# A change to a kernel

A Trainium2 kernel in Tile. Each change is traced through the code before it is run; then its result is given, and at the end why.

## The inputs

From the reference program:

~~~python
D_MODEL = 2048
BATCH = 1
SEQ = 256
DEPTH = 1
CHUNK = 64
N_META = 16
Q_BLOCK = 128
EPS = 1e-6
D_SSM = D_MODEL // 2
SSM_GROUP = 16
N_SSM_GROUPS = D_SSM // SSM_GROUP
SSM_STATE = 64
DT_MIN = 1e-3
DT_MAX = 1e-1
MLA_HEADS = 8
QK_NOPE = 128
QK_ROPE = 64
V_HEAD = 128
Q_LORA = 512
KV_LORA = 256
D_ATTN = MLA_HEADS * V_HEAD
ROPE_BASE = 10000.0
D_MIX = D_SSM + D_ATTN
D_IN = D_SSM + Q_LORA + KV_LORA + QK_ROPE
D_FF = 5504
CONV_W = 3
kernel_name = "hybrid_s5_mla_convffn_block"
_first_inputs = setup_inputs
_narrow_inputs = setup_inputs
~~~

The reference program's inputs, by name, type and shape:

~~~text
x: float32 [1, 256, 2048]
meta_tokens: float32 [16, 2048]
mix_norm: float32 [1, 2048]
w_in: float32 [1, 2048, 1856]
lam_re: float32 [1, 64, 64]
lam_im: float32 [1, 64, 64]
log_dt: float32 [1, 64]
b_re: float32 [1, 64, 64, 16]
b_im: float32 [1, 64, 64, 16]
c_re: float32 [1, 64, 16, 64]
c_im: float32 [1, 64, 16, 64]
d_skip: float32 [1, 1024]
w_glu: float32 [1, 1024, 1024]
b_glu: float32 [1, 1024]
q_a_norm: float32 [1, 512]
w_q_b: float32 [1, 512, 1536]
kv_a_norm: float32 [1, 256]
w_kv_b: float32 [1, 256, 2048]
out_norm_ssm: float32 [1, 1024]
out_norm_attn: float32 [1, 1024]
w_out: float32 [1, 2048, 2048]
ffn_norm: float32 [1, 2048]
w_up: float32 [1, 2048, 11008]
conv_w: float32 [1, 3, 5504]
conv_b: float32 [1, 5504]
w_down: float32 [1, 5504, 2048]
final_norm: float32 [2048]
~~~

## The kernel

This version passes the check below. Parts that the changes do not touch are left out, as marked.

~~~python
import math
import numpy as np
import concourse.bass as bass
import concourse.tile as tile
from concourse import mybir
from concourse.masks import make_identity
F32 = mybir.dt.float32
F32R = mybir.dt.float32r
BF16 = mybir.dt.bfloat16
I32 = mybir.dt.int32
AF = mybir.ActivationFunctionType
ALU = mybir.AluOpType
AX = mybir.AxisListType
PSUM = bass.MemoryType.PSUM
P = 128
RAW_BUFS = 4
SPLIT_BUFS = 3
D = 2048
KT = D // P
SEQ = 256
META = 16
L = SEQ + META
T0 = META - 2
TG = L - T0
DS = 1024
ST = DS // P
QL = 512
KVL = 256
H = 8
NOPE = 128
ROPE = 64
VH = 128
FF = 5504
FT = FF // P
EPS = 1e-6
SCALE = 1.0 / math.sqrt(NOPE + ROPE)
NEG = -1.0e30
G = 64
C = 16
NQ = G // 2
Q = 4
NJ = L // Q
VEC = {}
# ... lines 44 to 48 left out
NV = _o
TWO_PI_A = 6.28125
TWO_PI_B = float((np.array([2 * math.pi - TWO_PI_A], np.float32).view(np.uint32) & np.uint32(0xFFFFF000)).view(np.float32)[0])
TWO_PI_C = float(np.float32(2 * math.pi - TWO_PI_A - TWO_PI_B))
MAGIC = 12582912.0
LN2_A = 0.693359375
LN2_B = math.log(2.0) - LN2_A
CB = 8
class Stream:
    def __init__(self, nc, pool, src):
        self.nc, self.pool, self.src = nc, pool, src
        self.total = src.shape[0]
        self.loaded, self.split, self.left, self.n, self.first = [], [], [], 0, True
        self.done, self.half = 0, 28
    def load(self):
        n = self.n
        self.n += 1
        raw = self.pool.tile([P, CB, P], F32, name=f"raw{n}", tag="raw", bufs=RAW_BUFS)
        for i in range(2 if n == 0 else 1):
            part = slice(4 * i, 4 * i + 4) if n == 0 else slice(0, CB)
            dma = self.nc.sync.dma_start(out=raw[:, part].rearrange("p a b -> p (a b)"),
                                         in_=self.src[n][:, part.start * P:part.stop * P])
            self.last = dma.ins
        self.loaded.append(raw)
    def ahead(self, n):
        nc = self.nc
        while len(self.split) < n:
# ... lines 76 to 80 left out
            wh = self.pool.tile([P, CB, P], F32R, name="wh", tag="wh", bufs=SPLIT_BUFS)
            wl = self.pool.tile([P, CB, P], F32R, name="wl", tag="wl", bufs=SPLIT_BUFS)
# ... lines 83 to 97 left out
    def chunk(self):
        self.ahead(1)
        self.done += 1
        return self.split.pop(0)
    def blocks(self, n):
        k = 0
        while k < n:
            if not self.left:
                wh, wl = self.chunk()
                self.left = [(wh[:, i], wl[:, i]) for i in range(CB)]
                self.ahead(self.look)
            m = min(len(self.left), n - k)
            part, self.left = self.left[:m], self.left[m:]
            yield k, part
            k += m
            self.tick(0.33 * m)
    def gemm(self, ps, xs, start=True, stop=True):
        pe, n = self.nc.tensor, len(xs)
        for k, part in self.blocks(n):
            for i, (wh, wl) in enumerate(part):
                xh, xl = xs[k + i]
                pe.matmul(ps, lhsT=wh, rhs=xh, start=start and k + i == 0, stop=False)
                pe.matmul(ps, lhsT=wh, rhs=xl, start=False, stop=False)
            for i, (wh, wl) in enumerate(part):
                pe.matmul(ps, lhsT=wl, rhs=xs[k + i][0], start=False, stop=stop and k + i == n - 1)
    def gemm_half(self, ps, xs):
        pe = self.nc.tensor
        assert self.done == self.half and not self.left
        both = self.chunk()
        self.ahead(self.look)
        for k, x in enumerate(xs):
            for i, x_ in enumerate(x):
                pe.matmul(ps, lhsT=both[k // CB][:, k % CB], rhs=x_,
                          start=k + i == 0, stop=k + i == len(xs))
            self.tick(0.23)
    def gemm_wide(self, ps, xs):
        pe, n = self.nc.tensor, len(xs)
        def heads(k, part):
            for i, (wh, wl) in enumerate(part):
                pe.matmul(ps, lhsT=wh, rhs=xs[k + i], start=k + i == 0, stop=k + i == n - 1)
        def tails(k, part):
            for i, (wh, wl) in enumerate(part):
                pe.matmul(ps[:, 0], lhsT=wl, rhs=xs[k + i][:, 0], start=False, stop=False)
        for k, part in self.blocks(n):
            for f in (heads, tails) if k == 0 else (tails, heads):
                f(k, part)
def body(tc, nc, A, out, dbg=None):
    from contextlib import ExitStack, nullcontext
    v, s, pe, gp = nc.vector, nc.scalar, nc.tensor, nc.gpsimd
    def dump(name, ap):
        if dbg and name in dbg:
            nc.sync.dma_start(out=dbg[name], in_=ap)
    with ExitStack() as top:
        const = top.enter_context(tc.tile_pool(name="const", bufs=1))
        wpool = top.enter_context(tc.tile_pool(name="wpool", bufs=1))
        pmm = top.enter_context(tc.tile_pool(name="pmm", bufs=1, space=PSUM))
        W = Stream(nc, wpool, A["w_stream"])
        def ps_mm(name):
            return pmm.tile([P, 512], F32, name=name, tag="mm", bufs=2)
        def ps_ax(name, tag="sc"):
            return pmm.tile([P, 512], F32, name=name, tag=tag, bufs=2)
        vec = const.tile([P, NV], F32, name="vec")
        hT = const.tile([P, KT, L], F32, name="hT")
        prm = const.tile([P, 3, NQ], F32, name="prm")
        Bp = const.tile([P, 2, NQ, C], F32, name="Bp", tag="Bp")
        Cp = const.tile([P, 2, NQ, C], F32, name="Cp")
        dsk = const.tile([P, NQ], F32, name="dsk")
        rot = const.tile([P, 2, L], F32, name="rot")
        own = const.tile([32, 2], F32, name="own")
        def load(dst, src):
            nc.sync.dma_start(out=dst, in_=src)
        def load_h(k0, k1):
            load(hT[:, k0:k1, :], A["hT"][:, k0:k1, :])
# ... lines 171 to 182 left out
        W.load()
        def col(name, k):
            o = VEC[name] + k
            return vec[:, o:o + 1]
        ones = const.tile([P, P], F32, name="ones")
        v.memset(ones, 1.0)
        wm = ps_ax("warm")
        for _ in range(11):
            pe.matmul(wm[:, 0:P], lhsT=ones, rhs=ones, start=True, stop=True)
        ident = const.tile([P, P], F32, name="ident")
        make_identity(nc, ident)
        mq = const.tile([1, P], BF16, name="mq")
        gp.memset(mq, 0.0)
        gp.memset(mq[:, 0:64], 1.0)
        mneg = const.tile([1, 64], BF16, name="mneg")
        gp.memset(mneg, NEG)
        chains = []
        def tick(us):
            for c in list(chains):
                c[1] -= us
                while c[1] <= 0 and c in chains:
                    more = next(c[0], None)
                    if more is None:
                        chains.remove(c)
                    else:
                        c[1] += more
        def start(chain, us=0.0):
            chains.append([chain, us])
        def drain():
            while chains:
                tick(1.0)
        W.tick, W.look = tick, 0
        def rstd_cols(acc, n, width, nt, name, by_root=False):
# ... lines 216 to 220 left out
            def tiny(i, dt=F32):
                return const.tile([P, 4], dt, name=f"{i}_{name}", tag=f"rs_{i}", bufs=2)[0:nt, 0:nb]
# ... lines 223 to 238 left out
        def rstd(acc, n, width, nt, name, got, wait=5.0, urgent=False):
            r = const.tile([P, L], F32, name=f"r_{name}", tag="rs_r", bufs=2)[:, :width]
            got.append(r)
            with tc.high_priority() if urgent else nullcontext():
                y = rstd_cols(acc, n, width, nt, name)
            yield wait
            with tc.high_priority() if urgent else nullcontext():
                ps = ps_ax(f"pb_{name}")
                for b in range(width // nt):
                    pe.matmul(ps[:, b * nt:(b + 1) * nt], lhsT=y[:, b:b + 1].to_broadcast([nt, P]),
                              rhs=ident[0:nt, 0:nt], start=True, stop=True)
                s.copy(out=r, in_=ps[:, :width])
        def preload(func, after):
            d = const.tile([1, 1], F32, name="tbl", tag="tbl")
            s.activation(out=d, in_=after, func=func)
        def square_add(acc, x, width, first, eng=v):
            sq = const.tile([P, L], F32, name="sq", tag="sq", bufs=2)[:, :width]
            s.activation(out=acc if first else sq, in_=x, func=AF.Square)
            if not first:
                eng.tensor_tensor(out=acc, in0=acc, in1=sq, op=ALU.add)
        MUL, ADD, SUB = ALU.mult, ALU.add, ALU.subtract
        def tt(o, a, b, op):
            v.tensor_tensor(out=o, in0=a, in1=b, op=op)
        mix = top.enter_context(ExitStack())
        s5x = ExitStack()
        s5 = s5x.enter_context(tc.tile_pool(name="s5", bufs=1))
        att = mix.enter_context(tc.tile_pool(name="att", bufs=1, side="right"))
        hgx = ExitStack()
        hgp = hgx.enter_context(tc.tile_pool(name="hg", bufs=1, side="right"))
        hgh = hgp.tile([P, KT, L], F32R, name="hgh")
        hgl = hgp.tile([P, KT, L], F32R, name="hgl")
        u = s5.tile([P, ST, L], F32, name="u", tag="u_nat")
        u4 = s5.tile([P, NQ, NJ], F32, name="u4", tag="u4")
        acc = const.tile([P, L], F32, name="ss_h", tag="ss", bufs=2)
# ... lines 273 to 285 left out
        got = []
        start(rstd(acc, D, L, 68, "h", got, 10.0, True), 4.0)
        def z_tile(m, ps):
            c0 = T0 if 8 <= m < 12 else 0
            (W.gemm if m < 14 else W.gemm_half)(ps[:, :L - c0],
                                                [(hgh[:, k, c0:], hgl[:, k, c0:]) for k in range(KT)])
            return ps
        first.append(z_tile(4, ps_ax("pz4", "py")))
        for t_, src in ((Bp, "ssm_b"), (Cp, "ssm_c")):
# ... lines 295 to 300 left out
        load(own, A["own"])
        drain()
        r0 = got[0]
        def small(name):
            return s5.tile([P, NQ], F32, name=name)
        def exp_exact(o, x, tag):
# ... lines 307 to 316 left out
            ki = s5.tile([P, NQ], I32, name=f"ki{tag}")
# ... lines 318 to 325 left out
        n_, sn, cs = small("n_"), small("sn"), small("cs")
        v.tensor_scalar(out=n_, in0=ai, scalar1=1.0 / (2 * math.pi), scalar2=MAGIC, op0=MUL, op1=ADD)
        v.tensor_scalar(out=n_, in0=n_, scalar1=MAGIC, scalar2=None, op0=SUB)
        for c_ in (TWO_PI_A, TWO_PI_B, TWO_PI_C):
# ... lines 330 to 337 left out
        pw = s5.tile([P, 2, NQ, 5], F32, name="pw")
# ... lines 339 to 353 left out
        A4, A8, A16 = (s5.tile([P, 2, 2, NQ], F32, name=n) for n in ("A4", "A8", "A16"))
        gp.tensor_copy(out=A4[:, 0, 0], in_=pw[:, 0, :, 4])
        gp.tensor_copy(out=A4[:, 1, 0], in_=pw[:, 1, :, 4])
# ... lines 357 to 382 left out
        Bb = s5.tile([P, 2, NQ, C], F32, name="Bb")
        t1 = s5.tile([P, NQ, C], F32, name="t1", tag="T0")
# ... lines 385 to 393 left out
        dump("Bb", Bb)
        dump("pw", pw)
        Xs = [s5.tile([P, 4, 2, 4, 2, C], F32, name=f"X{i}", tag=f"xy{3 * i}") for i in range(2)]
        for X in Xs:
            gp.memset(X[0:64, :, :, :, 1, :], 0.0)
            gp.memset(X[64:128, :, :, :, 0, :], 0.0)
        S = s5.tile([P, NJ, 2, NQ], F32, name="S", tag="S")
        lins = [s5.tile([P, 2, 4, P], F32, name=f"lin{i}", tag=f"xy{i + 1}") for i in range(2)]
        def gtt(o, a, b, op):
            gp.tensor_tensor(out=o, in0=a, in1=b, op=op)
        def products(a, bb, qs, n, mul=gtt):
            ar_, ai_ = (x.unsqueeze(3).to_broadcast([P, 4, n, C]) for x in a)
            br_, bi_ = (bb[:, c_, qs].unsqueeze(2).to_broadcast([P, 4, n, C]) for c_ in range(2))
            w_ = "U" if mul is tt else "T"
            T = [s5.tile([P, 4, n, C], F32, name=w_, tag=f"{w_}{i}") for i in range(4)]
            mul(T[0], br_, ar_, MUL)
            mul(T[1], bi_, ai_, MUL)
            mul(T[2], br_, ai_, MUL)
            mul(T[3], bi_, ar_, MUL)
            return T
        def ssm_spread(t0, n):
            for qd in range(4):
                for i in range(4):
                    src = u[32 * qd:32 * qd + 32, t0:t0 + n, i:L:Q]
                    dst = u4[32 * i:32 * i + 32, 4 * t0 + qd:4 * (t0 + n):4, :]
                    if (qd + i) % 2:
                        v.tensor_copy(out=dst, in_=src)
                    else:
                        s.copy(out=dst, in_=src)
        def ssm_in(b):
            qs = slice(4 * b, 4 * b + 4)
            f, X = (tt if b % 2 else gtt), Xs[b % 2]
            T = products([pw[:, c_, qs, 3::-1] for c_ in range(2)], Bb, qs, 4, f)
            for g2 in range(2):
                h_ = slice(64 * g2, 64 * g2 + 64)
                f(X[h_, :, 0, :, g2, :], T[0][h_], T[1][h_], SUB)
                f(X[h_, :, 1, :, g2, :], T[2][h_], T[3][h_], ADD)
            lin = lins[b % 2]
            for c_ in range(2):
                pt = ps_ax(f"ptx{b}_{c_}", "pt")
                for q in range(4):
                    pe.transpose(pt[:, q * P:(q + 1) * P], X[:, q, c_].rearrange("p i g c -> p (i g c)"), ident)
                s.copy(out=lin[:, c_].rearrange("p q n -> p (q n)"), in_=pt)
            for c_ in range(2):
                ps = ps_ax(f"psin{b}_{c_}", "py")
                for q in range(4):
                    pe.matmul(ps[:, q * NJ:(q + 1) * NJ], lhsT=lin[:, c_, q, :], rhs=u4[:, 4 * b + q, :],
                              start=True, stop=True)
                s.copy(out=S[:, :, c_, qs].rearrange("p j q -> p q j"),
                       in_=ps[:, :4 * NJ].rearrange("p (q j) -> p q j", q=4))
            R = s5.tile([P, 2, NJ // 2, 2, 4], F32, name="R", tag=f"Yd{b % 2}")
            for step, a_ in ((2, A4), (4, A8)):
                n = NJ // step
                T = [R[:, r, :n] for r in range(2)]
                to = S[:, step - 1::step, :, qs]
                for r in range(2):
                    f(T[r], S[:, step // 2 - 1::step, :, qs],
                      a_[:, r, :, qs].unsqueeze(1).to_broadcast([P, n, 2, 4]), MUL)
                f(to, to, T[0], ADD)
                f(to, to, T[1][:, :, ::-1], ADD)
        def rotate(dst, src, c0, w_):
            sw = att.tile([P, L], F32, name="sw", tag="sw", bufs=2)[:, :w_]
            for blk in range(4):
                a_, b_ = 32 * blk, 32 * (blk ^ 1)
                s.copy(out=sw[b_:b_ + 32], in_=src[a_:a_ + 32])
            tt(sw, sw, rot[:, 1, c0:c0 + w_], MUL)
            tt(dst, src, rot[:, 0, c0:c0 + w_], MUL)
            tt(dst, dst, sw, ADD)
        def norm_split(acc, src, n, width, feat, gname, hi, lo, tag, pace=0.0):
            got = []
            yield from rstd(acc, feat, width, 68 if width == L else 86, tag, got)
            r_ = got[0]
            for k in range(n):
                with tc.issue_after(W.last_lo) if pace else nullcontext():
                    v.scalar_tensor_tensor(out=src[:, k], in0=src[:, k], scalar=col(gname, k), in1=r_,
                                           op0=MUL, op1=MUL)
                s.copy(out=hi[:, k], in_=src[:, k])
                tt(lo[:, k], src[:, k], hi[:, k].bitcast(F32), SUB)
                if pace:
                    yield pace
        def new_acc(tag, width):
            return const.tile([P, L], F32, name=f"ss_{tag}", tag="ss", bufs=2)[:, :width]
        W.look = SPLIT_BUFS - 1
        qa = att.tile([P, 4, TG], F32, name="qa", tag="qa")
        kva = att.tile([P, 2, L], F32, name="kva", tag="kva")
        kr = att.tile([P, L], F32, name="kr")
        qahl = att.tile([P, 2, 4, TG], F32R, name="qahl", tag="yb")
        qah, qal = qahl[:, 0], qahl[:, 1]
        kvhl = att.tile([P, 2, 2, L], F32R, name="kvhl", tag="kvhl")
        kvh, kvl = kvhl[:, 0], kvhl[:, 1]
        for m in range(15):
# ... lines 485 to 488 left out
            tt(dst, ps[:, :w_], r0[:, c0:], MUL)
            if m == 14:
                sw = att.tile([P, L], F32, name="sw", tag="sw", bufs=2)
# ... lines 492 to 503 left out
            if m in (3, 5, 7):
                ssm_spread(*{3: (0, 4), 5: (4, 2), 7: (6, 2)}[m])
            for b in {6: (0,), 7: (1, 2), 8: (3, 4), 9: (5, 6), 10: (7,)}.get(m, ()):
                ssm_in(b)
        dump("u", u)
        dump("qa", qa)
        dump("kva", kva)
        dump("S", S)
        hgx.close()
        late = mix.enter_context(tc.tile_pool(name="late", bufs=1, side="right", reuse_waits="tile"))
        krt = late.tile([P, L], F32, name="krt", tag="p_", bufs=2)
        rotate(krt, kr, 0, L)
        krr = att.tile([P, 2, L], F32, name="krr", tag="kva")
# ... lines 517 to 519 left out
        def ps_any(i):
            return ps_ax("pqkv", ("pt", "py")[i // 2 % 2]) if i // 2 % 3 else ps_mm("pqkv")
        qn = late.tile([P, H, TG], F32, name="qn", tag="n1")
        qr = att.tile([P, 4, TG], F32, name="qr", tag="qa")
        kn = late.tile([P, H, L], F32, name="kn", tag="n2")
# ... lines 525 to 540 left out
        pm = late.tile([2, H, META], F32, name="pm")
        mx8 = late.tile([2, H], F32, name="mx8")
# ... lines 543 to 550 left out
        KB = ((0, 72), (72, 72), (144, 128))
        V = late.tile([P, 3, H * VH], F32, name="V", tag="V")
        for b, (t0, n) in enumerate(KB):
# ... lines 554 to 562 left out
        dump("qn", qn)
        dump("qr", qr)
        dump("kn", kn)
        dump("krr", krt)
        dump("V0", V[0:72, 0])
        Yall = [s5.tile([P, 2, 4, 2, 5, C], F32, name=f"Yall{i}", tag=f"xy{i}") for i in range(4)]
        for b in range(8):
            qs = slice(4 * b, 4 * b + 4)
            Yb = Yall[b // 2][:, b % 2]
            T = products([pw[:, c_, qs, :] for c_ in range(2)], Cp, qs, 5)
            gtt(Yb[:, :, 0], T[0], T[1], ADD)
            gtt(Yb[:, :, 1], T[3], T[2], SUB)
        yb = att.tile([P, H, TG], F32, name="yb", tag="yb")
        pmz = att.tile([2, H, P], F32, name="pmz", tag="kvhl")
        gp.memset(pmz, 0.0)
        tt(pmz[:, :, 0:META], pm, mx8.unsqueeze(2).to_broadcast([2, H, META]), MUL)
        BL = ((0, 144, 80, 2), (144, 272, 208, 130))
        prob, pTs, pys = {}, {}, {}
        def scores(h):
# ... lines 582 to 587 left out
            st = late.tile([P, 3, 2], F32, name="st", tag="st", bufs=3)
            p_ = late.tile([P, 416], F32, name="p_", tag="p_", bufs=2)
# ... lines 590 to 603 left out
        def turn(h):
            p_ = prob.pop(h)
            pt1, py = ps_ax(f"pt{h}", "pt"), ps_ax(f"py{h}", "py")
            for kb in range(2):
                for b in range(2):
                    pe.transpose(pt1[0:72, 256 * kb + P * b:256 * kb + P * b + P],
                                 p_[:, BL[b][0] + 72 * kb:BL[b][0] + 72 * kb + 72], ident)
            pe.transpose(py[:, 382:510], p_[:, 288:416], ident)
            pe.matmul(py[:, 510:512], lhsT=pmz[:, h, :], rhs=ident[0:2, 0:2], start=True, stop=True)
            pT = late.tile([P, 642], F32, name="pT", tag="pT", bufs=2)
            s.copy(out=pT[0:72, 130:642], in_=pt1[0:72])
            v.tensor_copy(out=pT[:, 0:130], in_=py[:, 382:512])
            pTs[h], pys[h] = pT, py
        def values(h):
            pT, py = pTs.pop(h), pys.pop(h)
            hs = slice(h * VH, (h + 1) * VH)
            pe.matmul(py[:, 0:TG], lhsT=V[0:72, 0, hs], rhs=pT[0:72, P:P + TG], start=True, stop=False)
            pe.matmul(py[:, 2:TG], lhsT=V[0:72, 1, hs], rhs=pT[0:72, P + TG:], start=False, stop=False)
            pe.matmul(py[:, P + 2:TG], lhsT=V[:, 2, hs], rhs=pT[:, 0:P], start=False, stop=True)
            s.copy(out=yb[:, h], in_=py[:, 0:TG])
            square_add(yacc, yb[:, h], TG, h == 0)
            if h == H - 1:
                preload(AF.Gelu_apprx_tanh, yb[0:1, h, 0:1])
# ... lines 627 to 634 left out
        dump("yb", yb)
        ybh = late.tile([P, H, TG], F32R, name="ybh", tag="n1")
        ybl = late.tile([P, H, TG], F32R, name="ybl", tag="n2")
        start(norm_split(yacc, yb, H, TG, DS, "oattn", ybh, ybl, "yb", 1.5), 3.0)
        def fill(mul, tag, lo, hi, step, a_):
            n, h_ = len(range(lo, hi, step)), step // 2
            T = [s5.tile([P, 4, 2, NQ], F32, name="T", tag=f"{tag}{i}")[:, :n] for i in range(2)]
            E = S[:, lo:hi:step]
            for r in range(2):
                mul(T[r], S[:, lo - h_:hi - h_:step], a_[:, r].unsqueeze(1).to_broadcast([P, n, 2, NQ]), MUL)
            mul(E, E, T[0], ADD)
            mul(E, E, T[1][:, :, ::-1], ADD)
        fill(gtt, "T", 2, 3, 2, A4)
        for n in range(1, NJ // 4):
            j = 4 * n + 3
            pr_ = s5.tile([P, 2, 2, NQ], F32, name="pr_", tag="pr_", bufs=2)
# ... lines 651 to 656 left out
        dump("Hs", S)
        y4 = s5.tile([P, NQ, NJ], F32, name="y4", tag="u_nat")
        for b in range(8):
            qs = slice(4 * b, 4 * b + 4)
            tt(y4[:, qs], u4[:, qs], dsk[:, qs].unsqueeze(2).to_broadcast([P, 4, NJ]), MUL)
        Yd = [s5.tile([P, 4, 2, 4, 2, C], F32, name=f"Yd{i}", tag=f"Yd{i}") for i in range(2)]
        lit = s5.tile([P, 2, 4, P], F32, name="lit")
        BB = const.tile([P, 2, 4, 2, 2, C], F32, name="BB", tag="Bp")
        for i in range(2):
            gp.memset(Yd[i][0:64, :, :, :, 1, :], 0.0)
            gp.memset(Yd[i][64:128, :, :, :, 0, :], 0.0)
        gp.memset(BB[0:64, :, :, :, 1, :], 0.0)
        gp.memset(BB[64:128, :, :, :, 0, :], 0.0)
        gp.memset(lit, 0.0)
        g = late.tile([P, ST, L], F32, name="g", tag="V")
        def kernel_block(b):
            qs = slice(4 * b, 4 * b + 4)
            Yb, Yo, li, Bd = Yall[b // 2][:, b % 2], Yd[b % 2], lit[:, b % 2], BB[:, b % 2]
            for g2 in range(2):
                h_ = slice(64 * g2, 64 * g2 + 64)
                for c_ in range(2):
                    gp.tensor_copy(out=Bd[h_, :, c_, g2, :], in_=Bb[h_, c_, qs, :])
                    s.copy(out=Yo[h_, :, c_, :, g2, :], in_=Yb[h_, :, c_, 1:5])
            pk = ps_ax(f"pki{b}", "pt")
            for q in range(4):
                for c_ in range(2):
                    pe.matmul(pk[0:32, q * 64:(q + 1) * 64], lhsT=Bd[:, q, c_].rearrange("p g c -> p (g c)"),
                              rhs=Yb[:, q, c_, 0:4].rearrange("p k c -> p (k c)"), start=c_ == 0, stop=c_ == 1)
            v.tensor_tensor(out=li[0:32].rearrange("p q (k g c) -> p (q k) g c", k=4, g=2),
                            in0=pk[0:32, 0:256].rearrange("p (q c) -> p q c", c=C).unsqueeze(2)
                            .to_broadcast([32, 16, 2, C]),
                            in1=own.unsqueeze(1).unsqueeze(3).to_broadcast([32, 16, 2, C]), op=MUL)
            for i in range(1, 4):
                (s.copy, v.tensor_copy, v.tensor_copy)[i - 1](
                    out=li[32 * i:32 * i + 32, :, 32 * i:], in_=li[0:32, :, :P - 32 * i])
        def ssm_out(b):
            qs = slice(4 * b, 4 * b + 4)
            Yo, li = Yd[b % 2], lit[:, b % 2]
            py = ps_ax(f"pyo{b}", "py")
            for q in range(4):
                o_ = py[:, q * NJ:(q + 1) * NJ]
                pe.matmul(o_, lhsT=li[:, q, :], rhs=u4[:, 4 * b + q, :], start=True, stop=False)
                for c_ in range(2):
                    pe.matmul(o_[:, 1:], lhsT=Yo[:, q, c_].rearrange("p i g c -> p (i g c)"),
                              rhs=S[:, 0:NJ - 1, c_, 4 * b + q], start=False, stop=c_ == 1)
            tt(y4[:, qs, :], y4[:, qs, :], py[:, :4 * NJ].rearrange("p (q j) -> p q j", q=4), ADD)
            s.activation(out=y4[:, qs, :], in_=y4[:, qs, :], func=AF.Gelu_apprx_tanh)
        def gather(t0, n):
            for qd in range(4):
                for i in range(4):
                    src = y4[32 * i:32 * i + 32, 4 * t0 + qd:4 * (t0 + n):4, :]
                    dst = g[32 * qd:32 * qd + 32, t0:t0 + n, i:L:Q]
                    if (qd + i) % 2:
                        v.tensor_copy(out=dst, in_=src)
                    else:
                        s.copy(out=dst, in_=src)
        def gelu_split():
            for t0 in range(0, ST, 4):
                gather(t0, 4)
                yield 1.0
            for k in range(ST):
                s.copy(out=ghl[:, 0, k], in_=g[:, k, T0:])
                tt(ghl[:, 1, k], g[:, k, T0:], ghl[:, 0, k].bitcast(F32), SUB)
                yield 0.6
        kernel_block(0)
        for b in range(8):
            if b < 7:
                kernel_block(b + 1)
            tick(3.4)
            ssm_out(b)
        dump("y4", y4)
        preload(AF.Sigmoid, y4[0:1, NQ - 1, NJ - 1:NJ])
        ghl = s5.tile([P, 2, ST, TG], F32R, name="ghl", tag="S")
        start(gelu_split())
        def w_out(xh, xl, ds_, then=None):
            for d in ds_:
                ps = ps_mm("po")
                W.gemm(ps[:, :TG], [(xh[:, k], xl[:, k]) for k in range(8)])
                tt(hT[:, d, T0:], hT[:, d, T0:], ps[:, :TG], ADD)
                if then:
                    then(d)
        w_out(ybh, ybl, range(7))
        drain()
        ya = s5.tile([P, ST, TG], F32, name="ya", tag="u_nat")
        acc = new_acc("ya", TG)
        for m in range(ST):
            ps = ps_mm("pg")
            W.gemm(ps[:, :TG], [(ghl[:, 0, k], ghl[:, 1, k]) for k in range(8)])
            sg = late.tile([P, TG], F32, name="sg", tag="p_", bufs=2)
            s.activation(out=sg, in_=ps[:, :TG], func=AF.Sigmoid, bias=col("bglu", m))
            tt(ya[:, m], g[:, m, T0:], sg, MUL)
            if m == ST - 1:
                preload(AF.Silu, sg[0:1, 0:1])
            square_add(acc, ya[:, m], TG, m == 0)
        yah = att.tile([P, ST, TG], F32R, name="yah", tag="yb")
        yal = late.tile([P, ST, TG], F32R, name="yal", tag="V")
        start(norm_split(acc, ya, ST, TG, DS, "ossm", yah, yal, "ya", 1.2), 4.0)
# ... lines 754 to 757 left out
        up = upx.enter_context(tc.tile_pool(name="up", bufs=1, reuse_waits="tile"))
        h2 = up.tile([P, KT, 2, TG], F32R, name="h2")
        h2h, h2l = h2[:, :, 0], h2[:, :, 1]
        acc = const.tile([P, L], F32, name="ss_f", tag="ss", bufs=2)[:, :TG]
        def split_h2(k):
            s.activation(out=h2h[:, k], in_=hT[:, k, T0:], func=AF.Copy, scale=col("ffn", k))
            v.scalar_tensor_tensor(out=h2l[:, k], in0=hT[:, k, T0:], scalar=col("ffn", k),
                                   in1=h2h[:, k].bitcast(F32), op0=MUL, op1=SUB)
            square_add(acc, hT[:, k, T0:], TG, k == 0)
        w_out(yah, yal, range(16), split_h2)
        dump("h2", hT[:, :, T0:])
        mix.close()
        fp = top.enter_context(tc.tile_pool(name="ffn", bufs=1, side="right", reuse_waits="tile"))
        mm = fp.tile([P, FT, 2, SEQ], F32R, name="mm")
        got = []
        start(rstd(acc, D, TG, 86, "f", got), 3.0)
        for f in range(FT):
# ... lines 775 to 779 left out
            gt = up.tile([P, TG], F32, name="gt", tag="gt", bufs=2)
            tt(gt, psg, r2, MUL)
            cv = up.tile([P, SEQ], F32, name="cv", tag="cv", bufs=2)
# ... lines 783 to 788 left out
            vl = up.tile([P, SEQ], F32, name="vl", tag="vl", bufs=2)
# ... lines 790 to 796 left out
        acc = const.tile([P, L], F32, name="ss_o", tag="ss", bufs=2)[:, :SEQ]
# ... lines 798 to 812 left out
        with tc.tile_pool(name="res", bufs=1, reuse_waits="tile") as rp:
            for d4 in range(4):
                for tb in range(2):
# ... lines 816 to 819 left out
                    o = rp.tile([P, 512], F32, name="o", tag=f"o{d4}{tb}")
# ... lines 821 to 825 left out
def layout(x, meta_tokens, mix_norm, w_in, lam_re, lam_im, log_dt, b_re, b_im, c_re, c_im, d_skip, w_glu, b_glu,
# ... lines 827 to 829 left out
    A = {}
    h = np.concatenate([meta_tokens, x[0]], axis=0)
    A["hT"] = f(h.T.reshape(KT, P, L).transpose(1, 0, 2))
    def blocks(w, cols):
        w = w[:, cols]
        k, m = w.shape
        return w.reshape(k // P, P, m // P, P).transpose(2, 0, 1, 3).reshape(-1, P, P)
# ... lines 837 to 842 left out
    qn = (hd * 192 + ar(128)[None]).ravel()
    qr = (hd * 192 + 128 + ar(64)[None]).ravel()
# ... lines 845 to 857 left out
    def vc(a):
        return a.reshape(-1, P).T
# ... lines 860 to 863 left out
    def st(a):
        a = a.reshape((NQ, 2, 64) + a.shape[2:])
        return a.transpose((1, 2, 0) + tuple(range(3, a.ndim))).reshape((P, NQ) + a.shape[3:])
# ... lines 867 to 869 left out
    A["own"] = np.repeat(np.eye(2, dtype=np.float32), C, axis=0)
    A["ssm_d"] = f(np.tile(d_skip[0].reshape(NQ, 32).T, (4, 1)))
# ... lines 872 to 877 left out
def kernel(**inputs):
# ... lines 879 to 882 left out
    aps = {k: nc.dram_tensor(f"in_{k}", a.shape, mybir.dt.from_np(a.dtype), kind="ExternalInput").ap()
           for k, a in arrays.items()}
    o = nc.dram_tensor("out_dram", (SEQ, D), F32, kind="ExternalOutput").ap()
# ... lines 886 to 891 left out
~~~

## The check

Each version is built for the chip and then run in the instruction-level simulator with its race detector on. The run must end, and the outputs must be finite and agree with the reference within bounds. A version can fail by a data race, a semaphore race, a deadlock, NaN or inf, wrong values, a read of memory that it has not written, or a refusal by the build. The simulator fills memory that was never written with NaN and refuses most reads of bytes that still belong to an earlier tile. Tile gives a tile its slot at its first write; tiles of one tag take their slots in the order in which the code first writes them, while other ready work may be reordered; a deadlock over slots is found when the kernel is built. The race detector takes semaphore waits and drains, with what follows from them, as order. Queue order serves between TensorE's matmuls and transposes, except in the row-tile case below; on another engine it does not order a compute instruction's write after an earlier compute instruction's read, whatever the distance. It also counts as data races, when nothing orders them, two engines on one PSUM bank and 32-partition quadrant, reads included; two matmuls from different row tiles of one tiling mode into one bank and quadrant; and two Pool instructions in which different Q7 cores both read or both write the same 16 partitions, the cores being counted from each operand's start partition. A wait on an engine's compute instruction covers its earlier compute instructions. Most reads of SBUF or PSUM bytes last written under another tensor's name are refused, padding included.

## Change 1, to the kernel above

~~~diff
--- before.py
+++ after.py
@@ -40,6 +40,10 @@
 NQ = G // 2
 Q = 4
 NJ = L // Q
+NT = G // 4
+J0 = T0 // Q
+NS = NJ - J0
+TS = Q * NS
 VEC = {}
 _o = 0
 for _n, _w in (("mix", 16), ("ffn", 16), ("fin", 16), ("qa", 4), ("kva", 2), ("ossm", 8),
@@ -161,9 +165,8 @@
         prm = const.tile([P, 3, NQ], F32, name="prm")
         Bp = const.tile([P, 2, NQ, C], F32, name="Bp", tag="Bp")
         Cp = const.tile([P, 2, NQ, C], F32, name="Cp")
-        dsk = const.tile([P, NQ], F32, name="dsk")
+        dsk = const.tile([P, NT // 2, 2, C], F32, name="dsk")
         rot = const.tile([P, 2, L], F32, name="rot")
-        own = const.tile([32, 2], F32, name="own")
         def load(dst, src):
             nc.sync.dma_start(out=dst, in_=src)
         def load_h(k0, k1):
@@ -267,8 +270,8 @@
         hgp = hgx.enter_context(tc.tile_pool(name="hg", bufs=1, side="right"))
         hgh = hgp.tile([P, KT, L], F32R, name="hgh")
         hgl = hgp.tile([P, KT, L], F32R, name="hgl")
-        u = s5.tile([P, ST, L], F32, name="u", tag="u_nat")
-        u4 = s5.tile([P, NQ, NJ], F32, name="u4", tag="u4")
+        u = s5.tile([P, ST, Q, NJ], F32, name="u", tag="u_nat")
+        u4 = s5.tile([P, NT, 2, NJ], F32, name="u4", tag="u4")
         acc = const.tile([P, L], F32, name="ss_h", tag="ss", bufs=2)
         first = [ps_mm("pz0"), ps_mm("pz1"), ps_ax("pz2", "pt"), ps_ax("pz3", "pt")]
         for kq in range(4):
@@ -298,7 +301,6 @@
         load(vec[:, KT:], A["vecs"][:, KT:])
         load(dsk, A["ssm_d"])
         load(rot, A["rot"])
-        load(own, A["own"])
         drain()
         r0 = got[0]
         def small(name):
@@ -391,14 +393,9 @@
         tt(t1, Bp[:, 0], cib, MUL)
         tt(Bb[:, 1], Bb[:, 1], t1, ADD)
         v.tensor_scalar(out=Cp[:, 1], in0=Cp[:, 1], scalar1=-1.0, scalar2=None, op0=MUL)
-        dump("Bb", Bb)
-        dump("pw", pw)
-        Xs = [s5.tile([P, 4, 2, 4, 2, C], F32, name=f"X{i}", tag=f"xy{3 * i}") for i in range(2)]
-        for X in Xs:
-            gp.memset(X[0:64, :, :, :, 1, :], 0.0)
-            gp.memset(X[64:128, :, :, :, 0, :], 0.0)
+        X2 = s5.tile([P, 2, 2, 2, 2, Q, C], F32, name="X", tag="xy0")
         S = s5.tile([P, NJ, 2, NQ], F32, name="S", tag="S")
-        lins = [s5.tile([P, 2, 4, P], F32, name=f"lin{i}", tag=f"xy{i + 1}") for i in range(2)]
+        lin2 = s5.tile([P, 2, 2, 2, P], F32, name="lin", tag="xy1")
         def gtt(o, a, b, op):
             gp.tensor_tensor(out=o, in0=a, in1=b, op=op)
         def products(a, bb, qs, n, mul=gtt):
@@ -411,36 +408,39 @@
             mul(T[2], br_, ai_, MUL)
             mul(T[3], bi_, ar_, MUL)
             return T
-        def ssm_spread(t0, n):
-            for qd in range(4):
-                for i in range(4):
-                    src = u[32 * qd:32 * qd + 32, t0:t0 + n, i:L:Q]
-                    dst = u4[32 * i:32 * i + 32, 4 * t0 + qd:4 * (t0 + n):4, :]
-                    if (qd + i) % 2:
-                        v.tensor_copy(out=dst, in_=src)
-                    else:
-                        s.copy(out=dst, in_=src)
+        def ssm_spread():
+            for x in range(8):
+                t_lo, s2, g2 = x // 4, x // 2 % 2, x % 2
+                for i in range(Q):
+                    r = 64 * s2 + C * i
+                    load(u4[r:r + C, t_lo::2, g2, :], u[C * x:C * x + C, :, i, :])
         def ssm_in(b):
             qs = slice(4 * b, 4 * b + 4)
-            f, X = (tt if b % 2 else gtt), Xs[b % 2]
-            T = products([pw[:, c_, qs, 3::-1] for c_ in range(2)], Bb, qs, 4, f)
-            for g2 in range(2):
-                h_ = slice(64 * g2, 64 * g2 + 64)
-                f(X[h_, :, 0, :, g2, :], T[0][h_], T[1][h_], SUB)
-                f(X[h_, :, 1, :, g2, :], T[2][h_], T[3][h_], ADD)
-            lin = lins[b % 2]
-            for c_ in range(2):
-                pt = ps_ax(f"ptx{b}_{c_}", "pt")
-                for q in range(4):
-                    pe.transpose(pt[:, q * P:(q + 1) * P], X[:, q, c_].rearrange("p i g c -> p (i g c)"), ident)
-                s.copy(out=lin[:, c_].rearrange("p q n -> p (q n)"), in_=pt)
-            for c_ in range(2):
-                ps = ps_ax(f"psin{b}_{c_}", "py")
-                for q in range(4):
-                    pe.matmul(ps[:, q * NJ:(q + 1) * NJ], lhsT=lin[:, c_, q, :], rhs=u4[:, 4 * b + q, :],
-                              start=True, stop=True)
-                s.copy(out=S[:, :, c_, qs].rearrange("p j q -> p q j"),
-                       in_=ps[:, :4 * NJ].rearrange("p (q j) -> p q j", q=4))
+            f, X = (tt if b % 2 else gtt), X2[:, b % 2]
+            T = products([pw[:, c_, qs, 4:0:-1] for c_ in range(2)], Bb, qs, 4, f)
+            T = [t_.rearrange("p (t s) i c -> p t s (i c)", s=2) for t_ in T]
+            Xv = X.rearrange("p t r s i c -> p t r s (i c)")
+            f(Xv[:, :, 0], T[0], T[1], SUB)
+            f(Xv[:, :, 1], T[2], T[3], ADD)
+            lin = lin2[:, b % 2]
+            pt = ps_ax(f"ptx{b}", "pt")
+            for t in range(2):
+                for c_ in range(2):
+                    o_ = P * (2 * t + c_)
+                    pe.transpose(pt[:, o_:o_ + P], X[:, t, c_].rearrange("p s i c -> p (s i c)"), ident)
+            s.copy(out=lin.rearrange("p t r n -> p (t r n)"), in_=pt)
+            ps = [ps_ax(f"psin{b}_{s2}", "py") for s2 in range(2)]
+            for t in range(2):
+                for c_ in range(2):
+                    o_ = NJ * (2 * t + c_)
+                    for s2 in range(2):
+                        for g2 in range(2):
+                            k_, n_ = slice(64 * s2, 64 * s2 + 64), slice(64 * g2, 64 * g2 + 64)
+                            pe.matmul(ps[s2][n_, o_:o_ + NJ], lhsT=lin[k_, t, c_, n_], rhs=u4[k_, 2 * b + t, g2, :],
+                                      start=True, stop=True)
+            for s2 in range(2):
+                s.copy(out=S[:, :, :, 4 * b + s2:4 * b + 4:2].rearrange("p j r t -> p t r j"),
+                       in_=ps[s2][:, :4 * NJ].rearrange("p (t r j) -> p t r j", t=2, r=2))
             R = s5.tile([P, 2, NJ // 2, 2, 4], F32, name="R", tag=f"Yd{b % 2}")
             for step, a_ in ((2, A4), (4, A8)):
                 n = NJ // step
@@ -461,7 +461,7 @@
             tt(dst, dst, sw, ADD)
         def norm_split(acc, src, n, width, feat, gname, hi, lo, tag, pace=0.0):
             got = []
-            yield from rstd(acc, feat, width, 68 if width == L else 86, tag, got)
+            yield from rstd(acc, feat, width, {L: 68, TG: 86, TS: 65}[width], tag, got)
             r_ = got[0]
             for k in range(n):
                 with tc.issue_after(W.last_lo) if pace else nullcontext():
@@ -486,7 +486,10 @@
             w_ = L - c0
             ps = first[m] if m < len(first) else z_tile(m, ps_mm(f"pz{m}"))
             dst = u[:, m] if m < 8 else qa[:, m - 8] if m < 12 else kva[:, m - 12] if m < 14 else kr
-            tt(dst, ps[:, :w_], r0[:, c0:], MUL)
+            if m < 8:
+                tt(dst, ps[:, :L].rearrange("p (j i) -> p i j", i=Q), r0.rearrange("p (j i) -> p i j", i=Q), MUL)
+            else:
+                tt(dst, ps[:, :w_], r0[:, c0:], MUL)
             if m == 14:
                 sw = att.tile([P, L], F32, name="sw", tag="sw", bufs=2)
                 for e in range(2):
@@ -501,14 +504,10 @@
                 start(norm_split(acc, qa, 4, TG, QL, "qa", qah, qal, "qa"), 4.0)
             if m == 13:
                 start(norm_split(acc, kva, 2, L, KVL, "kva", kvh, kvl, "kva"), 4.0)
-            if m in (3, 5, 7):
-                ssm_spread(*{3: (0, 4), 5: (4, 2), 7: (6, 2)}[m])
-            for b in {6: (0,), 7: (1, 2), 8: (3, 4), 9: (5, 6), 10: (7,)}.get(m, ()):
+            if m == 7:
+                ssm_spread()
+            for b in {8: (0,), 9: (1, 2), 10: (3, 4), 11: (5, 6), 12: (7,)}.get(m, ()):
                 ssm_in(b)
-        dump("u", u)
-        dump("qa", qa)
-        dump("kva", kva)
-        dump("S", S)
         hgx.close()
         late = mix.enter_context(tc.tile_pool(name="late", bufs=1, side="right", reuse_waits="tile"))
         krt = late.tile([P, L], F32, name="krt", tag="p_", bufs=2)
@@ -560,18 +559,40 @@
                     pe.matmul(ps[:n], lhsT=kvl[:, k, xs], rhs=wvf[k][0][:, cs_], start=False, stop=False)
                     pe.matmul(ps[:n], lhsT=kvh[:, k, xs], rhs=wvf[k][1][:, cs_], start=False, stop=k == 1)
                 s.copy(out=V[:n, b, cs_], in_=ps[:n])
-        dump("qn", qn)
-        dump("qr", qr)
-        dump("kn", kn)
-        dump("krr", krt)
-        dump("V0", V[0:72, 0])
-        Yall = [s5.tile([P, 2, 4, 2, 5, C], F32, name=f"Yall{i}", tag=f"xy{i}") for i in range(4)]
+        Y = s5.tile([P, NQ, 2, Q, C], F32, name="Y")
         for b in range(8):
             qs = slice(4 * b, 4 * b + 4)
-            Yb = Yall[b // 2][:, b % 2]
-            T = products([pw[:, c_, qs, :] for c_ in range(2)], Cp, qs, 5)
-            gtt(Yb[:, :, 0], T[0], T[1], ADD)
-            gtt(Yb[:, :, 1], T[3], T[2], SUB)
+            T = products([pw[:, c_, qs, 0:Q] for c_ in range(2)], Cp, qs, Q)
+            gtt(Y[:, qs, 0], T[0], T[1], ADD)
+            gtt(Y[:, qs, 1], T[3], T[2], SUB)
+        def kernel_blocks():
+            pk = [ps_ax(f"pk{g2}", "pt") for g2 in range(2)]
+            for t in range(NT):
+                for s2 in range(2):
+                    q, r = 2 * t + s2, 32 * (2 * (t % 2) + s2)
+                    for c_ in range(2):
+                        for g2 in range(2):
+                            k_ = slice(64 * g2, 64 * g2 + 64)
+                            pe.matmul(pk[g2][r:r + 32, 64 * (t // 2):64 * (t // 2) + 64],
+                                      lhsT=Bb[k_, c_, 2 * t:2 * t + 2, :].rearrange("p s c -> p (s c)"),
+                                      rhs=Y[k_, q, c_].rearrange("p k c -> p (k c)"), start=c_ == 0, stop=c_ == 1,
+                                      tile_position=(64 * g2, r))
+            ks = const.tile([P, NT // 2, 2, Q * C], F32, name="ks", tag="Bp")
+            for g2 in range(2):
+                src = pk[g2].rearrange("p (t k) -> p t k", k=Q * C)
+                tt(ks[:, :, g2, 0:C], src[:, :, 0:C], dsk[:, :, g2], ADD)
+                s.copy(out=ks[:, :, g2, C:], in_=src[:, :, C:])
+            for t_lo in range(2):
+                gp.memset(li[t_lo], 0.0)
+                for s2 in range(2):
+                    r = 32 * (2 * t_lo + s2) + C * s2
+                    for i in range(Q):
+                        w_ = C * (Q - i)
+                        o_ = 64 * s2 + C * i
+                        load(li[t_lo][o_:o_ + C, :, :, C * i:].rearrange("p t g n -> p (t g) n"),
+                             ks[r:r + C, :, :, 0:w_].rearrange("p t g n -> p (t g) n"))
+        li = [s5.tile([P, NT // 2, 2, Q * C], F32, name=f"li{i}", tag=f"xy{i}") for i in range(2)]
+        kernel_blocks()
         yb = att.tile([P, H, TG], F32, name="yb", tag="yb")
         pmz = att.tile([2, H, P], F32, name="pmz", tag="kvhl")
         gp.memset(pmz, 0.0)
@@ -632,7 +653,6 @@
                 turn(h - 1)
             if h >= 2:
                 values(h - 2)
-        dump("yb", yb)
         ybh = late.tile([P, H, TG], F32R, name="ybh", tag="n1")
         ybl = late.tile([P, H, TG], F32R, name="ybl", tag="n2")
         start(norm_split(yacc, yb, H, TG, DS, "oattn", ybh, ybl, "yb", 1.5), 3.0)
@@ -654,103 +674,77 @@
             if n % 2 == 0:
                 fill(tt, "U", j - 6, j, 4, A8)
                 fill(*((tt, "U") if n == NJ // 4 - 1 else (gtt, "T")), j - 7, j, 2, A4)
-        dump("Hs", S)
-        y4 = s5.tile([P, NQ, NJ], F32, name="y4", tag="u_nat")
-        for b in range(8):
-            qs = slice(4 * b, 4 * b + 4)
-            tt(y4[:, qs], u4[:, qs], dsk[:, qs].unsqueeze(2).to_broadcast([P, 4, NJ]), MUL)
-        Yd = [s5.tile([P, 4, 2, 4, 2, C], F32, name=f"Yd{i}", tag=f"Yd{i}") for i in range(2)]
-        lit = s5.tile([P, 2, 4, P], F32, name="lit")
-        BB = const.tile([P, 2, 4, 2, 2, C], F32, name="BB", tag="Bp")
-        for i in range(2):
-            gp.memset(Yd[i][0:64, :, :, :, 1, :], 0.0)
-            gp.memset(Yd[i][64:128, :, :, :, 0, :], 0.0)
-        gp.memset(BB[0:64, :, :, :, 1, :], 0.0)
-        gp.memset(BB[64:128, :, :, :, 0, :], 0.0)
-        gp.memset(lit, 0.0)
-        g = late.tile([P, ST, L], F32, name="g", tag="V")
-        def kernel_block(b):
-            qs = slice(4 * b, 4 * b + 4)
-            Yb, Yo, li, Bd = Yall[b // 2][:, b % 2], Yd[b % 2], lit[:, b % 2], BB[:, b % 2]
+        y4 = s5.tile([P, NT, 2, NJ], F32, name="y4", tag="u_nat")
+        g = late.tile([P, ST, Q, NS], F32, name="g", tag="V")
+        def ssm_out(b):
+            py = [[ps_ax(f"pyo{b}_{g2}{s2}", ("py", "pt")[g2]) for s2 in range(2)] for g2 in range(2)]
+            H_ = [slice(64 * e, 64 * e + 64) for e in range(2)]
+            for n in range(4):
+                t = 4 * b + n
+                for g2 in range(2):
+                    for s2 in range(2):
+                        pe.matmul(py[g2][s2][H_[s2], n * NJ:(n + 1) * NJ], lhsT=li[t % 2][H_[s2], t // 2, g2, :],
+                                  rhs=u4[H_[s2], t, g2, :], start=n == 0, stop=False, skip_group_check=True)
+            for n in range(4):
+                for c_ in range(2):
+                    for s2 in range(2):
+                        q = 2 * (4 * b + n) + s2
+                        for g2 in range(2):
+                            pe.matmul(py[g2][s2][H_[s2], n * NJ + 1:(n + 1) * NJ],
+                                      lhsT=Y[H_[g2], q, c_].rearrange("p k c -> p (k c)"),
+                                      rhs=S[H_[g2], 0:NJ - 1, c_, q],
+                                      start=False, stop=n == 3 and c_ == 1, skip_group_check=True)
             for g2 in range(2):
-                h_ = slice(64 * g2, 64 * g2 + 64)
-                for c_ in range(2):
-                    gp.tensor_copy(out=Bd[h_, :, c_, g2, :], in_=Bb[h_, c_, qs, :])
-                    s.copy(out=Yo[h_, :, c_, :, g2, :], in_=Yb[h_, :, c_, 1:5])
-            pk = ps_ax(f"pki{b}", "pt")
-            for q in range(4):
-                for c_ in range(2):
-                    pe.matmul(pk[0:32, q * 64:(q + 1) * 64], lhsT=Bd[:, q, c_].rearrange("p g c -> p (g c)"),
-                              rhs=Yb[:, q, c_, 0:4].rearrange("p k c -> p (k c)"), start=c_ == 0, stop=c_ == 1)
-            v.tensor_tensor(out=li[0:32].rearrange("p q (k g c) -> p (q k) g c", k=4, g=2),
-                            in0=pk[0:32, 0:256].rearrange("p (q c) -> p q c", c=C).unsqueeze(2)
-                            .to_broadcast([32, 16, 2, C]),
-                            in1=own.unsqueeze(1).unsqueeze(3).to_broadcast([32, 16, 2, C]), op=MUL)
-            for i in range(1, 4):
-                (s.copy, v.tensor_copy, v.tensor_copy)[i - 1](
-                    out=li[32 * i:32 * i + 32, :, 32 * i:], in_=li[0:32, :, :P - 32 * i])
-        def ssm_out(b):
-            qs = slice(4 * b, 4 * b + 4)
-            Yo, li = Yd[b % 2], lit[:, b % 2]
-            py = ps_ax(f"pyo{b}", "py")
-            for q in range(4):
-                o_ = py[:, q * NJ:(q + 1) * NJ]
-                pe.matmul(o_, lhsT=li[:, q, :], rhs=u4[:, 4 * b + q, :], start=True, stop=False)
-                for c_ in range(2):
-                    pe.matmul(o_[:, 1:], lhsT=Yo[:, q, c_].rearrange("p i g c -> p (i g c)"),
-                              rhs=S[:, 0:NJ - 1, c_, 4 * b + q], start=False, stop=c_ == 1)
-            tt(y4[:, qs, :], y4[:, qs, :], py[:, :4 * NJ].rearrange("p (q j) -> p q j", q=4), ADD)
-            s.activation(out=y4[:, qs, :], in_=y4[:, qs, :], func=AF.Gelu_apprx_tanh)
-        def gather(t0, n):
-            for qd in range(4):
-                for i in range(4):
-                    src = y4[32 * i:32 * i + 32, 4 * t0 + qd:4 * (t0 + n):4, :]
-                    dst = g[32 * qd:32 * qd + 32, t0:t0 + n, i:L:Q]
-                    if (qd + i) % 2:
-                        v.tensor_copy(out=dst, in_=src)
-                    else:
-                        s.copy(out=dst, in_=src)
+                for s2 in range(2):
+                    s.activation(out=y4[H_[s2], 4 * b:4 * b + 4, g2, :],
+                                 in_=py[g2][s2][H_[s2], :4 * NJ].rearrange("p (t j) -> p t j", t=4),
+                                 func=AF.Gelu_apprx_tanh)
+        def gather():
+            for x in range(8):
+                t_lo, s2, g2 = x // 4, x // 2 % 2, x % 2
+                for i in range(Q):
+                    r = 64 * s2 + C * i
+                    load(g[C * x:C * x + C, :, i, :], y4[r:r + C, t_lo::2, g2, J0:])
         def gelu_split():
-            for t0 in range(0, ST, 4):
-                gather(t0, 4)
-                yield 1.0
             for k in range(ST):
-                s.copy(out=ghl[:, 0, k], in_=g[:, k, T0:])
-                tt(ghl[:, 1, k], g[:, k, T0:], ghl[:, 0, k].bitcast(F32), SUB)
+                s.copy(out=ghl[:, 0, k], in_=g[:, k].rearrange("p i j -> p (i j)"))
+                tt(ghl[:, 1, k], g[:, k].rearrange("p i j -> p (i j)"), ghl[:, 0, k].bitcast(F32), SUB)
                 yield 0.6
-        kernel_block(0)
-        for b in range(8):
-            if b < 7:
-                kernel_block(b + 1)
+        for b in range(4):
             tick(3.4)
             ssm_out(b)
-        dump("y4", y4)
-        preload(AF.Sigmoid, y4[0:1, NQ - 1, NJ - 1:NJ])
-        ghl = s5.tile([P, 2, ST, TG], F32R, name="ghl", tag="S")
-        start(gelu_split())
+        gather()
+        preload(AF.Sigmoid, y4[0:1, NT - 1, 1, NJ - 1:NJ])
+        ghl = s5.tile([P, 2, ST, TS], F32R, name="ghl", tag="S")
+        start(gelu_split(), 8.0)
         def w_out(xh, xl, ds_, then=None):
             for d in ds_:
                 ps = ps_mm("po")
-                W.gemm(ps[:, :TG], [(xh[:, k], xl[:, k]) for k in range(8)])
-                tt(hT[:, d, T0:], hT[:, d, T0:], ps[:, :TG], ADD)
+                w_ = xh.shape[-1]
+                W.gemm(ps[:, :w_], [(xh[:, k], xl[:, k]) for k in range(8)])
+                if w_ == TG:
+                    tt(hT[:, d, T0:], hT[:, d, T0:], ps[:, :TG], ADD)
+                else:
+                    o_ = hT[:, d, Q * J0:].rearrange("p (j i) -> p i j", i=Q)
+                    tt(o_, o_, ps[:, :TS].rearrange("p (i j) -> p i j", i=Q), ADD)
                 if then:
                     then(d)
         w_out(ybh, ybl, range(7))
         drain()
-        ya = s5.tile([P, ST, TG], F32, name="ya", tag="u_nat")
-        acc = new_acc("ya", TG)
+        ya = s5.tile([P, ST, TS], F32, name="ya", tag="u_nat")
+        acc = new_acc("ya", TS)
         for m in range(ST):
             ps = ps_mm("pg")
-            W.gemm(ps[:, :TG], [(ghl[:, 0, k], ghl[:, 1, k]) for k in range(8)])
-            sg = late.tile([P, TG], F32, name="sg", tag="p_", bufs=2)
-            s.activation(out=sg, in_=ps[:, :TG], func=AF.Sigmoid, bias=col("bglu", m))
-            tt(ya[:, m], g[:, m, T0:], sg, MUL)
+            W.gemm(ps[:, :TS], [(ghl[:, 0, k], ghl[:, 1, k]) for k in range(8)])
+            sg = late.tile([P, TS], F32, name="sg", tag="p_", bufs=2)
+            s.activation(out=sg, in_=ps[:, :TS], func=AF.Sigmoid, bias=col("bglu", m))
+            tt(ya[:, m], g[:, m].rearrange("p i j -> p (i j)"), sg, MUL)
             if m == ST - 1:
                 preload(AF.Silu, sg[0:1, 0:1])
-            square_add(acc, ya[:, m], TG, m == 0)
-        yah = att.tile([P, ST, TG], F32R, name="yah", tag="yb")
-        yal = late.tile([P, ST, TG], F32R, name="yal", tag="V")
-        start(norm_split(acc, ya, ST, TG, DS, "ossm", yah, yal, "ya", 1.2), 4.0)
+            square_add(acc, ya[:, m], TS, m == 0)
+        yah = att.tile([P, ST, TS], F32R, name="yah", tag="yb")
+        yal = late.tile([P, ST, TS], F32R, name="yal", tag="V")
+        start(norm_split(acc, ya, ST, TS, DS, "ossm", yah, yal, "ya", 1.2), 4.0)
         w_out(ybh, ybl, range(7, 16))
         assert not chains
         s5x.close()
@@ -765,7 +759,6 @@
                                    in1=h2h[:, k].bitcast(F32), op0=MUL, op1=SUB)
             square_add(acc, hT[:, k, T0:], TG, k == 0)
         w_out(yah, yal, range(16), split_h2)
-        dump("h2", hT[:, :, T0:])
         mix.close()
         fp = top.enter_context(tc.tile_pool(name="ffn", bufs=1, side="right", reuse_waits="tile"))
         mm = fp.tile([P, FT, 2, SEQ], F32R, name="mm")
@@ -867,8 +860,12 @@
     A["ssm_lam"] = f(np.stack([st(lam_re[0]), st(lam_im[0]), st(np.repeat(log_dt[0][:, None], 64, axis=1))], axis=1))
     A["ssm_b"] = f(np.stack([st(b_re[0]), st(b_im[0])], axis=1))
     A["ssm_c"] = f(np.stack([st(c_re[0].transpose(0, 2, 1)), st(c_im[0].transpose(0, 2, 1))], axis=1))
-    A["own"] = np.repeat(np.eye(2, dtype=np.float32), C, axis=0)
-    A["ssm_d"] = f(np.tile(d_skip[0].reshape(NQ, 32).T, (4, 1)))
+    d = d_skip[0].reshape(NT // 2, 2, 2, 2, C)
+    dm = np.zeros((2, 2, 2, C, NT // 2, 2, C), np.float32)
+    for c in range(C):
+        for s2 in range(2):
+            dm[:, s2, s2, c, :, :, c] = d[:, :, s2, :, c].transpose(1, 0, 2)
+    A["ssm_d"] = f(dm.reshape(P, NT // 2, 2, C))
     pos = np.arange(L, dtype=np.float32)
     inv = (1.0 / (np.float32(10000.0) ** (np.arange(0, ROPE, 2, dtype=np.float32) / np.float32(ROPE)))).astype(np.float32)
     ang = (inv[:, None] * pos[None, :]).astype(np.float64)
~~~

### Trace

**Step 1: the hunks in order.**
- Constants: NT=16, J0=14//4=3, NS=65, TS=260.
- `dsk` becomes [P,8,2,C] (1 KiB); `own` is gone, with its load.
- `u` becomes [P,8,Q,NJ]; `u4` becomes [P,16,2,68].
- `X2` (tag xy0) and `lin2` (tag xy1) replace `Xs` and `lins`.
- `ssm_spread` becomes 32 DMAs. `ssm_in` uses K=64 matmuls into two "py" banks.
- `norm_split` takes width 260 with nt=65. The `u` evacuation is permuted. The ssm schedule moves to m=8..12.
- `Y` [P,32,2,4,16] replaces `Yall`. `kernel_blocks` fills two "pt" banks with 32-row outputs, then `ks` (tag Bp), then `li` (xy0, xy1) by DMA.
- `ssm_out` handles 4 tiles per trip in four banks of tags py and pt. `gather` is now DMA.
- `ghl`, `ya`, `yah`, `yal` and `sg` are 260 wide; `w_out` has two forms. Dumps are removed. The host builds a diagonal `ssm_d`.

**Step 2: space.** Does anything outgrow its place? In s5, the old xy tags took 4×5120, `lit` 4096, Yd 2×4096, and the T tags 4×1280, 37888 B. The new ones are xy 2×4096, `Y` 16384, `R` 2×2176, T 4×1024, 33024 B. U keeps n=4. `ghl` is 2·8·260·4=16640 against `S` at 17408. `yah` at 8320 exceeds `yb` (8256) by 64 B. `const` grows by under 1 KiB. `yal` (8320) fits V's 12288. Some allocations are unseen, so the exact total cannot be formed; the visible growth is small.

**Step 3: spread and channel map.** Does `u4` get every byte? Take x=5: t_lo=1, s2=0, g2=1. For i=0, rows 0:16 of `u4[.., 1::2, 1, :]` (8 entries × 68) receive `u[80:96, :, 0, :]` (8×68). The rows 64·s2+16·i cover 0..127, and (t_lo, g2) cover the middle dims. Group 8k+x equals 4t+2s2+g2 with t=2k+t_lo. `if m == 7` follows the last write of `u`, and Tile tracks the DMA. Each DMA steps partitions only in dim 0, which is what the Trainium skill's DMA page requires. All written.

**Step 4: powers.** `X` now takes `pw[..., 4:0:-1]` where it took `3::-1`; `Y` takes 0:4 where the output took 1:5. The state carries one extra factor of A and the output one less, so the product is unchanged. The local kernel used powers 0:4 before and still does. The recursion with A4 and A8 is linear and commutes with that factor.

**Step 5: `ssm_in` banks.** Do row tiles mix? The line is `pe.matmul(ps[s2][n_, ...], lhsT=lin[k_, ...], rhs=u4[k_, ...])` with k_ set by s2. Bank ps[0] gets row tile 0 only and ps[1] gets row tile 64 only. The output halves n_ are column tiles, which may share a bank. Columns reach 68·3+68=272, inside 512. The bank index follows the row tile, so they do not mix. ScalarE reads are ordered after the matmuls by dependency.

**Step 6: `kernel_blocks`.** `pk[g2]` takes `tile_position=(64 * g2, r)`, again one row tile per bank. First trip t=0: r=0, then 32. Last trip t=15: r=64, 96, columns 448:512. All four quadrants × 512 columns are written before `src` is read. c_=0 and c_=1 of one output are separated only by the other bank's matmul, so no other `start=True` in that bank intervenes. The later starts clear bits of finished columns, not data. `ks` column 0:C is written by VectorE from PSUM plus SBUF (one PSUM input, legal), the rest by ScalarE. `ks` takes Bp's slot after `Bb` was computed; Tile orders that.

**Step 7: `li`.** `li[t_lo]` is zeroed by Pool and then overwritten by DMA. For i=3, w_=16: destination rows o_:o_+16, columns 48:64, source columns 0:16. For i=0, 64 columns match. The source row r=32(2·t_lo+s2)+16·s2 selects the s2 diagonal of the lhsT pair. Each load overlaps only zeros, which Tile orders.

**Step 8: `ssm_out`, trip b=0.** Four banks: py[0][0], py[0][1] in tag py; py[1][0], py[1][1] in tag pt. The first loop issues `py[g2][s2][H_[s2], ...], lhsT=li[t % 2][H_[s2], ...]`, so the row tile is 64·s2. The second issues `py[g2][s2][H_[s2], ...]` with `lhsT=Y[H_[g2], q, c_]`, so the row tile is 64·g2. Are these the same row tile for each bank?
- g2=0,s2=0: row tiles 0 and 0. Same.
- g2=0,s2=1: first 64, then 0. Different, output partitions 64:128.
- g2=1,s2=0: first 0, then 64. Different, output partitions 0:64.
- g2=1,s2=1: 64 and 64.

Both kinds have K=64 and M=64, one tiling mode, and write the same bank and quadrants; columns also overlap (1:68 for n=0).

**Step 9: is there an order?** The last `li` matmul into py[0][1] is n=3,g2=0,s2=1; two matmuls for g2=1 follow, then the second loop begins, whose third matmul is n=0,c_=0,s2=1,g2=0, into the same bank from row tile 0. No engine reads `py` until the activations after both loops, so no semaphore return from PE lies in the printed stretch. The Y matmuls wait at most on `S` and `Y`, made by Pool and VectorE, which do not depend on these `li` matmuls. The Trainium skill's PSUM page says different row tiles may not access one bank at once and that software must synchronise them; queue order is not enough here. `skip_group_check=True` only silences the group check. The pair is unordered.

**Step 10: the rest.** The flags: `start=n == 0` clears the bank's quadrants once, n=1..3 find clear bits and overwrite, and the Y matmuls add. Sound numerically. `gather` writes all of `g`: 8 k × 4 i × 65. The i-major `ghl`, `ya` and the `w_out` permutation agree: hT columns 12:272 give 65×4. `{L: 68, TG: 86, TS: 65}`: 260/65=4 columns, fitting `tiny`'s 4. These close.

**Step 11: weighing.** Values, space and fills look sound as printed. The forecast is a PSUM conflict in `ssm_out`, where banks py[0][1] and py[1][0] take matmuls from two row tiles with nothing between; it recurs in all four trips and on practically every schedule.

Verdict before the run: it fails with a data race (chance of passing: 5 in 100).

### Result

The version failed with a data race.

~~~text
PsumBankConflict: PSUM bank conflict (core 0): PE WRITE(pyo0_10_2908) and the earlier PE WRITE(pyo0_10_2908) both use PSUM bank 4, partitions 0-31, and nothing orders them: the earlier instruction is PE instruction #1406 and engine PE is only synchronized with PE instructions through #1393. PSUM collision: two Tensor Engine matmuls from different row tiles (stationary operands at SBUF partitions 0 and 64, tiling mode 64x64) write the same PSUM bank quadrant (partitions 0-63 and 0-63) without ordering. The PE array runs different row tiles of one tiling mode concurrently; on trn2 this is NRT error 1004 (PSUM_COLLISION) at 4 or more fp32 columns per matmul and silently wrong sums at 1-2 columns.
Prior Instruction I-2924 :  PE Matmult out=[dt.float32@pyo0_10_2908_set+204:[[512, 64], [1, 68]]] in=[dt.float32@u4_127_set+476:[[2176, 64], [1, 68]], dt.float32@li1_2264_set+192:[[1024, 64], [1, 64]]] start_tensor_calc=False stop_tensor_calc=False tile_size=(64, 64) tile_position=(0, 0) 
Current Instruction I-2927 :  PE Matmult wait:S[Pool_49]>=170 out=[dt.float32@pyo0_10_2908_set+1:[[512, 64], [1, 67]]] in=[dt.float32@S_734_set+278528:[[4352, 64], [64, 67]], dt.float32@Y_2182_set+262144:[[4096, 64], [1, 64]]] start_tensor_calc=False stop_tensor_calc=False tile_size=(64, 64) tile_position=(64, 0) 
~~~

## Trying a fix

Steps 8 and 9 found this fault: I-2924, an `li` matmul from row tile 0, and I-2927, a `Y` matmul from row tile 64, share pyo0_10, bank 4. PE is synchronized only through #1393, before #1406. A repair must give each row tile its own bank.

~~~diff
--- before.py
+++ after.py
@@ -685,5 +685,6 @@
                     for s2 in range(2):
                         pe.matmul(py[g2][s2][H_[s2], n * NJ:(n + 1) * NJ], lhsT=li[t % 2][H_[s2], t // 2, g2, :],
-                                  rhs=u4[H_[s2], t, g2, :], start=n == 0, stop=False, skip_group_check=True)
+                                  rhs=u4[H_[s2], t, g2, :], start=n == 0, stop=g2 != s2 and n == 3,
+                                  skip_group_check=True)
             for n in range(4):
                 for c_ in range(2):
@@ -691,13 +692,19 @@
                         q = 2 * (4 * b + n) + s2
                         for g2 in range(2):
-                            pe.matmul(py[g2][s2][H_[s2], n * NJ + 1:(n + 1) * NJ],
+                            pe.matmul(py[g2][g2][H_[s2], n * NJ + 1:(n + 1) * NJ],
                                       lhsT=Y[H_[g2], q, c_].rearrange("p k c -> p (k c)"),
                                       rhs=S[H_[g2], 0:NJ - 1, c_, q],
-                                      start=False, stop=n == 3 and c_ == 1, skip_group_check=True)
+                                      start=g2 != s2 and n == 0 and c_ == 0, stop=n == 3 and c_ == 1,
+                                      skip_group_check=True)
             for g2 in range(2):
                 for s2 in range(2):
-                    s.activation(out=y4[H_[s2], 4 * b:4 * b + 4, g2, :],
-                                 in_=py[g2][s2][H_[s2], :4 * NJ].rearrange("p (t j) -> p t j", t=4),
-                                 func=AF.Gelu_apprx_tanh)
+                    yo = y4[H_[s2], 4 * b:4 * b + 4, g2, :]
+                    src = py[g2][s2][H_[s2], :4 * NJ].rearrange("p (t j) -> p t j", t=4)
+                    if g2 != s2:
+                        far = py[g2][g2][H_[s2], :4 * NJ].rearrange("p (t j) -> p t j", t=4)
+                        s.copy(out=yo, in_=src)
+                        tt(yo[:, :, 1:], yo[:, :, 1:], far[:, :, 1:], ADD)
+                        src = yo
+                    s.activation(out=yo, in_=src, func=AF.Gelu_apprx_tanh)
         def gather():
             for x in range(8):
~~~

Banks [0][0] and [1][0] now take only row tile 0, [0][1] and [1][1] only row tile 64. Crossed state sums use the free partition half of `py[g2][g2]`; their own start clears only those quadrants. VectorE adds one PSUM input and skips the unwritten first column of each tile. No space is added. The risk is a simulator clearing bits beyond the quadrant, or a later fault that the abort hid. Chance of passing: 82 in 100.

The patched version read memory that it had not written, or went out of bounds.

~~~text
RuntimeError: Attempt to read data for sbuf tensor ybh_2716 (id: 346) accessed memory that's potentially conflicting with
  - qn_1765 (line 521, 
~~~

### A second try, on top of the first

The bank conflict is no longer reported, and a fault that it hid now shows. The message, which is cut after `(line 521,`, says that a read of `ybh` meets bytes of `qn`, the earlier n1 tile. The `norm_split` chain that writes `ybh` starts with 3.0, waits 5.0 in `rstd`, then paces at 1.5: block 0 falls at 8.0, block 3 at 12.5, block 7 at 18.5. Eight trips of `tick(3.4)` gave 27.2. Change 1 halved the trips in `for b in range(4):`, which leaves 13.6, so blocks 4 to 7 are not written when the first `w_out(ybh, ybl, range(7))` reads all eight before its own tick. With this start, wait and pace kept, a repair must supply at least 18.5. Doubling the trip's tick keeps the pacing. The `ya` chain needs 18.6 at most and gets 23.76 from nine gemms.

~~~diff
--- before.py
+++ after.py
@@ -719,5 +719,5 @@
                 yield 0.6
         for b in range(4):
-            tick(3.4)
+            tick(6.8)
             ssm_out(b)
         gather()
~~~

Four ticks of 6.8 restore 27.2, so all eight blocks of `ybh` and `ybl` are written in the code before the first matmul names them, and the chain ends before `gelu_split` starts. No tile or byte is added. Its vector and scalar work now interleaves with fewer, larger trips, which Tile orders. The remaining risk is a later fault in the 260-wide output path, which has not run yet. Chance of passing: 86 in 100.

The patched version passed the check.

The pass confirms that four ticks of 6.8 have all of `ybh` and `ybl` written before `w_out` reads them, and, with the first patch, that the banks no longer clash in the simulator; the patched version was not run on a chip. The first try's "must give each row tile its own bank" is too strong: a wait that orders the two row tiles' matmuls, or different quadrants of the bank, would also serve. The second try's sums take it that lines 651 to 656, which are left out, hold no tick. Both patches cure their faults. The first gives up summing the crossed quarters wholly in PSUM, for a copy and an add each; the last only makes the pacing coarser. The printed lines show no further place.

## Why change 1 failed

The rule for the first fault is in the Trainium skill's PSUM page: different row tiles of one tiling mode may not write one bank and quadrant unordered. Before change 1 each matmul of `ssm_out` contracted over all 128 partitions, so no bank had a second row tile. A chip could be harmed too: the page gives error 1004 at 4 or more fp32 columns, and these have 68 and 67. That was not run.

The rule for the second is that a read finds only what earlier code has written. A chain writes only as far as the ticks before the read carry it. Eight trips protected `ybh` before.

The trace in hindsight. The forecast of a data race was right. Steps 8 and 9 decided it. Step 8 named both faulty banks; step 9 worked out the `py[0][1]` pair, whose Y matmul is third, while the message stops at `py[1][0]`, whose Y matmul is second.

The trace missed the second fault. Step 11 found values and fills sound, but no step added up the ticks of the `yb` chain after the trips of `ssm_out` fell from eight to four.

Step 2 is false in "the T tags 4×1280" and "T 4×1024": `t1` [P, NQ, C] has tag T0 and takes 2048 B, so the sums are 38656 and 34048, not 37888 and 33024. Space still shrinks.

Step 9's "`S` and `Y`, made by Pool and VectorE" is false for `S`: ScalarE also writes it in `ssm_in`. The conclusion stands.

Step 4 assumes the powers in `pw`, filled in left-out lines. The patched version keeps those powers, the row mapping of `gather` and the 260-wide `g` as change 1 wrote them, so its pass bears them out together in the simulator, though no run tested one alone.

To carry over. When a matmul is cut into row tiles, list for each PSUM bank and quadrant the start partition of every stationary operand, across all the loops that write there; if it differs between matmuls of one tiling mode and nothing but queue order stands between, the writes can collide. When a loop that paces a chain loses trips, add up the chain's ticks again before the first read of what it writes.
